# Earlier reload of the first normalised rows on the sync queue, and the tap multiplies of the short convolution on GpSimd

A Trainium2 kernel in raw Bass, reviewed for correctness before it was run.

## The reference

~~~python
import jax, jax.numpy as jnp
from jax import lax
import numpy as np
D_MODEL = 1024
BATCH = 1
SEQ = 1024
DEPTH = 1
DEC_BATCH = 8
DEC_SEQ = 16
PAST_LEN = 512
CHUNK = 64
Q_BLOCK = 128
N_HEADS = 8
QK_NOPE = 64
QK_ROPE = 32
V_HEAD = 64
Q_LORA = 256
KV_LORA = 128
ROPE_THETA = 10000.0
MLA_SCALE = (QK_NOPE + QK_ROPE) ** -0.5
CONV_WIDTH = 512
CONV_K = 3
MIX_WIDTH = N_HEADS * V_HEAD + CONV_WIDTH
IN_WIDTH = Q_LORA + KV_LORA + QK_ROPE + 3 * CONV_WIDTH
SPLITS = [Q_LORA, Q_LORA + KV_LORA, Q_LORA + KV_LORA + QK_ROPE,
          Q_LORA + KV_LORA + QK_ROPE + CONV_WIDTH, Q_LORA + KV_LORA + QK_ROPE + 2 * CONV_WIDTH]
N_MEM = 256
X_HEADS = 4
X_HEAD_DIM = D_MODEL // X_HEADS
X_SCALE = X_HEAD_DIM ** -0.5
N_GROUPS = 4
EXPERTS_PER_GROUP = 8
N_EXPERTS = N_GROUPS * EXPERTS_PER_GROUP
TOP_K = 2
D_EXPERT = 512
MOE_BLOCK = 128
ALPHA = (2 * DEPTH) ** 0.25
BETA = (8 * DEPTH) ** -0.25
LN_EPS = 1e-5
RMS_EPS = 1e-6
kernel_name = "hybrid_mla_shortconv_hiermoe_stream_step"
def layer_norm(x, g, b):
    xf = x.astype(jnp.float32)
    mu = xf.mean(-1, keepdims=True)
    var = jnp.square(xf - mu).mean(-1, keepdims=True)
    return ((xf - mu) * lax.rsqrt(var + LN_EPS) * g.astype(jnp.float32) + b.astype(jnp.float32)).astype(x.dtype)
def rms_norm(x, g):
    xf = x.astype(jnp.float32)
    return (xf * lax.rsqrt(jnp.mean(xf * xf, -1, keepdims=True) + RMS_EPS) * g.astype(jnp.float32)).astype(x.dtype)
def rope(x, pos):
    half = QK_ROPE // 2
    inv = ROPE_THETA ** (-jnp.arange(half, dtype=jnp.float32) / half)
    ang = pos.astype(jnp.float32)[:, None] * inv[None, :]
    ang = ang.reshape(ang.shape[0], *([1] * (x.ndim - 3)), half)
    cos, sin = jnp.cos(ang), jnp.sin(ang)
    xf = x.astype(jnp.float32)
    x1, x2 = xf[..., :half], xf[..., half:]
    return jnp.concatenate([x1 * cos - x2 * sin, x1 * sin + x2 * cos], -1).astype(x.dtype)
def mla_scores(qn, qr, kn, kr):
    s = jnp.einsum('bqhd,bkhd->bhqk', qn, kn) + jnp.einsum('bqhr,bkr->bhqk', qr, kr)
    return s.astype(jnp.float32) * MLA_SCALE
def mla_attend_prompt(qn, qr, kn, kr, v):
    B, S = qn.shape[:2]
    key_chunk = jnp.arange(S) // CHUNK
    def block(i):
        s0 = i * Q_BLOCK
        qn_b = lax.dynamic_slice_in_dim(qn, s0, Q_BLOCK, axis=1)
        qr_b = lax.dynamic_slice_in_dim(qr, s0, Q_BLOCK, axis=1)
        sc = mla_scores(qn_b, qr_b, kn, kr)
        q_chunk = (s0 + jnp.arange(Q_BLOCK)) // CHUNK
        sc = jnp.where(key_chunk[None, :] <= q_chunk[:, None], sc, -jnp.inf)
        p = jax.nn.softmax(sc, axis=-1).astype(v.dtype)
        return jnp.einsum('bhqk,bkhd->bqhd', p, v)
    out = lax.map(block, jnp.arange(S // Q_BLOCK))
    return out.transpose(1, 0, 2, 3, 4).reshape(B, S, N_HEADS * V_HEAD)
def mla_attend_all(qn, qr, kn, kr, v):
    B, S = qn.shape[:2]
    p = jax.nn.softmax(mla_scores(qn, qr, kn, kr), axis=-1).astype(v.dtype)
    return jnp.einsum('bhqk,bkhd->bqhd', p, v).reshape(B, S, N_HEADS * V_HEAD)
def token_mixer(x, pos, lat_past, kr_past, conv_past, lp):
    B, S, _ = x.shape
    proj = x @ lp['w_in']
    cq, ckv, kr, gb, gc, gv = jnp.split(proj, SPLITS, axis=-1)
    cq = rms_norm(cq, lp['q_norm_g'])
    ckv = rms_norm(ckv, lp['kv_norm_g'])
    kr = rope(kr, pos)
    q = (cq @ lp['w_uq']).reshape(B, S, N_HEADS, QK_NOPE + QK_ROPE)
    qn, qr = q[..., :QK_NOPE], rope(q[..., QK_NOPE:], pos)
    if lat_past is None:
        lat, kr_all = ckv, kr
    else:
        lat = jnp.concatenate([lat_past, ckv], axis=1)
        kr_all = jnp.concatenate([kr_past, kr], axis=1)
    kv = (lat @ lp['w_ukv']).reshape(B, lat.shape[1], N_HEADS, QK_NOPE + V_HEAD)
    kn, v = kv[..., :QK_NOPE], kv[..., QK_NOPE:]
    if lat_past is None:
        attn = mla_attend_prompt(qn, qr, kn, kr_all, v)
    else:
        attn = mla_attend_all(qn, qr, kn, kr_all, v)
    u = gc * gv
    if conv_past is None:
        u_all = jnp.pad(u, ((0, 0), (CONV_K - 1, 0), (0, 0)))
    else:
        u_all = jnp.concatenate([conv_past, u], axis=1)
    cw = lp['conv_w']
    conv = cw[0] * u_all[:, 0:S]
    for k in range(1, CONV_K):
        conv = conv + cw[k] * u_all[:, k:k + S]
    y_conv = gb * conv
    out = jnp.concatenate([attn, y_conv], axis=-1) @ lp['w_out']
    return out, ckv, kr, u_all[:, -(CONV_K - 1):]
def memory_kv(mem, w_xk, w_xv):
    B = mem.shape[0]
    mk = (mem @ w_xk).reshape(B, N_MEM, X_HEADS, X_HEAD_DIM)
    mv = (mem @ w_xv).reshape(B, N_MEM, X_HEADS, X_HEAD_DIM)
    return mk, mv
def cross_attend(x, mk, mv, w_xq, w_xo):
    B, S, _ = x.shape
    q = (x @ w_xq).reshape(B, S, X_HEADS, X_HEAD_DIM)
    sc = jnp.einsum('bqhd,bmhd->bhqm', q, mk).astype(jnp.float32) * X_SCALE
    p = jax.nn.softmax(sc, axis=-1).astype(mv.dtype)
    o = jnp.einsum('bhqm,bmhd->bqhd', p, mv).reshape(B, S, D_MODEL)
    return o @ w_xo
def hier_moe(x, lp):
    shp = x.shape
    xt = x.reshape(-1, shp[-1])
    T = xt.shape[0]
    TK = T * TOP_K
    logits_g = (xt @ lp['w_router_group']).astype(jnp.float32) + lp['b_router_group'].astype(jnp.float32)
    p_g = jax.nn.softmax(logits_g, axis=-1)
    g = jnp.argmax(logits_g, axis=-1)
    rows = jnp.arange(T)
    pg = p_g[rows, g]
    logits_e = (xt @ lp['w_router_expert']).astype(jnp.float32).reshape(T, N_GROUPS, EXPERTS_PER_GROUP)
    logits_e = logits_e + lp['b_router_expert'].astype(jnp.float32)
    le = logits_e[rows, g]
    top_v, top_i = lax.top_k(le, TOP_K)
    gate = (jax.nn.softmax(top_v, axis=-1) * pg[:, None]).reshape(-1)
    eid = (g[:, None] * EXPERTS_PER_GROUP + top_i).reshape(-1)
    tok = jnp.repeat(rows, TOP_K)
    order = jnp.argsort(eid, stable=True)
    se, stok, sgate = eid[order], tok[order], gate[order]
    counts = jnp.zeros((N_EXPERTS,), jnp.int32).at[eid].add(1)
    starts = jnp.cumsum(counts) - counts
    padded = (counts + MOE_BLOCK - 1) // MOE_BLOCK * MOE_BLOCK
    pends = jnp.cumsum(padded)
    pstarts = pends - padded
    dest = pstarts[se] + jnp.arange(TK) - starts[se]
    n_blocks = -(-TK // MOE_BLOCK) + N_EXPERTS
    P = n_blocks * MOE_BLOCK
    buf_tok = jnp.zeros((P,), jnp.int32).at[dest].set(stok)
    buf_gate = jnp.zeros((P,), jnp.float32).at[dest].set(sgate)
    block_e = jnp.minimum(jnp.searchsorted(pends, jnp.arange(n_blocks) * MOE_BLOCK, side='right'), N_EXPERTS - 1)
    w_g, w_u, w_d = lp['w_exp_gate'], lp['w_exp_up'], lp['w_exp_down']
    def expert_block(args):
        e, toks, wts = args
        xb = xt[toks]
        h = jax.nn.silu(xb @ w_g[e]) * (xb @ w_u[e])
        return (h @ w_d[e]) * wts[:, None].astype(xt.dtype)
    yb = lax.map(expert_block, (block_e, buf_tok.reshape(n_blocks, MOE_BLOCK), buf_gate.reshape(n_blocks, MOE_BLOCK)))
    out = jnp.zeros_like(xt).at[buf_tok].add(yb.reshape(P, shp[-1]))
    return out.reshape(shp)
def encoder_layer(x, pos, mk, mv, lat_past, kr_past, conv_past, lp):
    a, lat_new, kr_new, conv_new = token_mixer(x, pos, lat_past, kr_past, conv_past, lp)
    x = layer_norm(ALPHA * x + a, lp['ln1_g'], lp['ln1_b'])
    x = layer_norm(ALPHA * x + cross_attend(x, mk, mv, lp['w_xq'], lp['w_xo']), lp['ln2_g'], lp['ln2_b'])
    x = layer_norm(ALPHA * x + hier_moe(x, lp), lp['ln3_g'], lp['ln3_b'])
    return x, lat_new, kr_new, conv_new
def setup_inputs(seed: int = 0) -> dict:
    key = jax.random.key(seed)
    ks = iter(jax.random.split(key, 40))
    def nrm(shape, scale=1.0):
        return jax.random.normal(next(ks), shape, jnp.float32) * scale
    L = DEPTH
    D = D_MODEL
    return {
        'x_prompt': nrm((BATCH, SEQ, D)),
        'x_sample': nrm((DEC_BATCH, DEC_SEQ, D)),
        'cache_kv_latent': nrm((L, DEC_BATCH, PAST_LEN, KV_LORA)),
        'cache_k_rope': nrm((L, DEC_BATCH, PAST_LEN, QK_ROPE)),
        'cache_conv': nrm((L, DEC_BATCH, CONV_K - 1, CONV_WIDTH)),
        'cache_mem_k': nrm((L, DEC_BATCH, N_MEM, X_HEADS, X_HEAD_DIM)),
        'cache_mem_v': nrm((L, DEC_BATCH, N_MEM, X_HEADS, X_HEAD_DIM), BETA),
        'mem_prompt': nrm((BATCH, N_MEM, D)),
        'w_in': nrm((L, D, IN_WIDTH), D ** -0.5),
        'q_norm_g': 1.0 + nrm((L, Q_LORA), 0.02),
        'kv_norm_g': 1.0 + nrm((L, KV_LORA), 0.02),
        'w_uq': nrm((L, Q_LORA, N_HEADS * (QK_NOPE + QK_ROPE)), Q_LORA ** -0.5),
        'w_ukv': nrm((L, KV_LORA, N_HEADS * (QK_NOPE + V_HEAD)), KV_LORA ** -0.5),
        'conv_w': nrm((L, CONV_K, CONV_WIDTH), CONV_K ** -0.5),
        'w_out': nrm((L, MIX_WIDTH, D), MIX_WIDTH ** -0.5 * BETA),
        'ln1_g': 1.0 + nrm((L, D), 0.02),
        'ln1_b': nrm((L, D), 0.02),
        'w_xq': nrm((L, D, D), D ** -0.5),
        'w_xk': nrm((L, D, D), D ** -0.5),
        'w_xv': nrm((L, D, D), D ** -0.5 * BETA),
        'w_xo': nrm((L, D, D), D ** -0.5 * BETA),
        'ln2_g': 1.0 + nrm((L, D), 0.02),
        'ln2_b': nrm((L, D), 0.02),
        'w_router_group': nrm((L, D, N_GROUPS), D ** -0.5),
        'b_router_group': nrm((L, N_GROUPS), 0.01),
        'w_router_expert': nrm((L, D, N_GROUPS * EXPERTS_PER_GROUP), D ** -0.5),
        'b_router_expert': nrm((L, N_GROUPS, EXPERTS_PER_GROUP), 0.01),
        'w_exp_gate': nrm((L, N_EXPERTS, D, D_EXPERT), D ** -0.5),
        'w_exp_up': nrm((L, N_EXPERTS, D, D_EXPERT), D ** -0.5),
        'w_exp_down': nrm((L, N_EXPERTS, D_EXPERT, D), D_EXPERT ** -0.5 * BETA),
        'ln3_g': 1.0 + nrm((L, D), 0.02),
        'ln3_b': nrm((L, D), 0.02),
    }
def reference(x_prompt, x_sample, cache_kv_latent, cache_k_rope, cache_conv, cache_mem_k, cache_mem_v,
              mem_prompt, w_in, q_norm_g, kv_norm_g, w_uq, w_ukv, conv_w, w_out, ln1_g, ln1_b,
              w_xq, w_xk, w_xv, w_xo, ln2_g, ln2_b, w_router_group, b_router_group,
              w_router_expert, b_router_expert, w_exp_gate, w_exp_up, w_exp_down, ln3_g, ln3_b):
    pos_p = jnp.arange(x_prompt.shape[1])
    pos_s = cache_kv_latent.shape[2] + jnp.arange(x_sample.shape[1])
    xp, xs = x_prompt, x_sample
    lat_p, kr_p, conv_p, mk_p, mv_p = [], [], [], [], []
    lat_s, kr_s, conv_s = [], [], []
    for l in range(DEPTH):
        lp = dict(w_in=w_in[l], q_norm_g=q_norm_g[l], kv_norm_g=kv_norm_g[l], w_uq=w_uq[l], w_ukv=w_ukv[l],
                  conv_w=conv_w[l], w_out=w_out[l], ln1_g=ln1_g[l], ln1_b=ln1_b[l], w_xq=w_xq[l], w_xo=w_xo[l],
                  ln2_g=ln2_g[l], ln2_b=ln2_b[l], w_router_group=w_router_group[l],
                  b_router_group=b_router_group[l], w_router_expert=w_router_expert[l],
                  b_router_expert=b_router_expert[l], w_exp_gate=w_exp_gate[l], w_exp_up=w_exp_up[l],
                  w_exp_down=w_exp_down[l], ln3_g=ln3_g[l], ln3_b=ln3_b[l])
        mk, mv = memory_kv(mem_prompt, w_xk[l], w_xv[l])
        xp, lat_new, kr_new, conv_new = encoder_layer(xp, pos_p, mk, mv, None, None, None, lp)
        lat_p.append(lat_new); kr_p.append(kr_new); conv_p.append(conv_new); mk_p.append(mk); mv_p.append(mv)
        xs, lat_new, kr_new, conv_new = encoder_layer(xs, pos_s, cache_mem_k[l], cache_mem_v[l],
                                                      cache_kv_latent[l], cache_k_rope[l], cache_conv[l], lp)
        lat_s.append(lat_new); kr_s.append(kr_new); conv_s.append(conv_new)
    return (xp, xs, jnp.stack(lat_p), jnp.stack(kr_p), jnp.stack(conv_p), jnp.stack(mk_p), jnp.stack(mv_p),
            jnp.stack(lat_s), jnp.stack(kr_s), jnp.stack(conv_s))
_drawn_inputs = setup_inputs
def setup_inputs(seed=0):
    import zlib
    import numpy as np
    out = dict(_drawn_inputs(seed))
    spreads = {}
    factors = {'q_norm_g': 21.542,
     'b_router_group': 21.37,
     'b_router_expert': 15.986,
     'ln3_g': 7.669,
     'ln3_b': 8.024}
    for name, (base, spread) in spreads.items():
        noise = np.random.default_rng([zlib.crc32(name.encode()), seed]).standard_normal(out[name].shape)
        drawn = base * np.exp(spread * noise) if base else spread * noise
        out[name] = __import__('jax').numpy.asarray(drawn.astype(out[name].dtype))
    for name, factor in factors.items():
        out[name] = (out[name] * factor).astype(out[name].dtype)
    return out
~~~

## The kernel before

This version passed the check below.

Parts that the change does not touch are left out, as marked.

~~~python
import concourse.bass as bass
from concourse import mybir
from contextlib import ExitStack, contextmanager
def consts_table():
    import numpy as np
    p = np.arange(128)
    ident = np.eye(128, dtype=np.float32)
    tri = (p[:, None] < p[None, :]).astype(np.float32)
    ones = np.ones((128, 128), np.float32)
    half = 16
    inv = (np.float32(10000.0) ** (-np.arange(half, dtype=np.float32) / np.float32(half))).astype(np.float32)
    rope = np.zeros((128, 9, 64), np.float32)
    for t in range(9):
        pos = (t * 128 + p if t < 8 else 512 + p % 16).astype(np.float32)
        ang = pos[:, None] * inv[None, :]
        c, s = np.cos(ang).astype(np.float32), np.sin(ang).astype(np.float32)
        rope[:, t] = np.concatenate([c, c, -s, s], 1)
    iota = np.broadcast_to(p.astype(np.float32), (128, 128))
    slot = 2 * (128 * np.arange(9)[None, :, None] + p[:, None, None]) + np.arange(2)[None, None, :] + 1
    return np.ascontiguousarray(np.concatenate(
        [ident, tri, ones, rope.reshape(128, -1), iota, slot.reshape(128, -1).astype(np.float32)], 1), np.float32)
class Count:
    def __init__(self, name):
        self.name, self.fixed, self.local, self.turn = name, 0, 0, None
    def next(self, by=1):
        self.local += by
        return by
# ... lines 28 to 36 left out
def encoder_layer_kernel(nc, A, O):
    f32, f32r, i32, u32 = mybir.dt.float32, mybir.dt.float32r, mybir.dt.int32, mybir.dt.uint32
    ALU, ACT, AX = mybir.AluOpType, mybir.ActivationFunctionType, mybir.AxisListType
    ds = bass.ds
    P, D, NT, PT = 128, 1024, 9, 8
    NB, ROWS, PAST = 8, 16, 512
    H, DN, DR, DV = 8, 64, 32, 64
    HW = DN + DR
    QL, KL, CW = 256, 128, 512
    INW = QL + KL + DR + 3 * CW
    XH, XD, MEM = 4, 256, 256
    NG, EG, NE, FE = 4, 8, 32, 512
    KT = D // P
    ALPHA = 2.0 ** 0.25
    MLA_SCALE, X_SCALE = float(HW) ** -0.5, float(XD) ** -0.5
    ORDER = (2, 4, 6, 7, 5, 3, 1, 0)
    NORMS = 2 * NT
    LN_EPS, RMS_EPS = 1e-5, 1e-6
    FAR = -1e30
# ... lines 56 to 79 left out
    q_dram = nc.dram_tensor("q_rows", [NT * P, H * HW], f32).ap()
    u_dram = nc.dram_tensor("u_rows_prompt", [PT * P + 2, CW], f32).ap()
    us_dram = nc.dram_tensor("u_rows_sample", [NB, ROWS + 2, CW], f32).ap()
    gb_dram = nc.dram_tensor("gate_rows", [NT * P, CW], f32).ap()
    x1_dram = nc.dram_tensor("x1_rows", [NT * P, D], f32).ap()
    x2_dram = nc.dram_tensor("x2_rows", [NT * P, D], f32).ap()
    ye_dram = nc.dram_tensor("expert_rows", [2 * NT * P, D], f32).ap()
    ye_pairs = ye_dram.rearrange("(r k) d -> r k d", k=2)
    ctx = ExitStack()
    with ctx:
        def sb(name, shape, dt=f32):
            return ctx.enter_context(nc.sbuf_tensor(name, shape, dt))[tuple(slice(None) for _ in shape)]
        def sem(name):
            return ctx.enter_context(nc.semaphore(name))
# ... lines 94 to 98 left out
        with nc.sbuf_tensor("x_high0", [P, D], f32r) as first:
            x_high = [first[:, :]]
        conv_w = sb("conv_w_rows", [P, 3, CW])
        w_router = sb("w_router", [P, KT, NG + NE])
        b_router = sb("b_router", [P, NG + NE])
# ... lines 104 to 108 left out
        with nc.sbuf_tensor("x_high1", [P, D], f32r) as second:
# ... lines 110 to 126 left out
        ARENA, ROUNDED = 47872, 30720
        with nc.sbuf_tensor("arena", [P, ARENA], f32) as whole:
            arena = whole[:, :]
        with nc.sbuf_tensor("below", [P, 24576], f32) as lower:
            below = lower[:, :]
        LOWS = 39168 + 3 * D, 39168 + 7552
        x_low = []
        with nc.sbuf_tensor("below_lows", [P, LOWS[0]], f32), nc.sbuf_tensor("x_low0", [P, D], f32r) as first, \
                nc.sbuf_tensor("between_lows", [P, LOWS[1] - LOWS[0] - D], f32), nc.sbuf_tensor("x_low1", [P, D], f32r) as second:
            x_low += [first[:, :], second[:, :]]
        rounded = sb("rounded", [P, ROUNDED], f32r)
        beside = sb("beside", [P, ARENA - ROUNDED])
# ... lines 139 to 154 left out
        WA, KEEP = 0, 3 * KT * D
# ... lines 156 to 160 left out
        ATT = KEEP + 6400
        attn = area(ATT, PT, H * DV)
        VAL = ATT + 4096
        value = area(VAL, PT, H * DV)
        WORK = VAL + 4096
# ... lines 166 to 202 left out
        gain2 = area(46336, D)
        xa = [pair(43264, D)] + [pair(KEEP, D)] * 3
        oT = beside[:, ATT - ROUNDED:ATT - ROUNDED + NT * D].rearrange("p (t k c) -> p t k c", t=NT, k=KT)
        qxT_p, probs, probsT = area(40192, KT, 2 * P), pair(42240, D), area(44288, KT, 2 * P)
        q_sample, qxT_s = area(40192, D), conv_w[:, 0:2, :].rearrange("p a c -> p (a c)").rearrange("p (k c) -> p k c", k=KT)
        xr2, res2 = pair(KEEP, D), pair(26624, D)
        qx_b, px_b, pxT_b = area(28928, KT, 32), area(29184, MEM), area(29440, 2, P)
        x2T, po_b = area(29696, KT, P), area(28928 - 256, MEM)
        mk_b, mv_b, mkT_b = area(40192, 2, D), area(42240, 2, D), area(44288, KT, MEM)
        CH = 12
# ... lines 213 to 216 left out
        xg, yo = ([beside[:, at + u * D:at + (u + 1) * D] for u in (0, 1)] for at in (4 * D, 6 * D))
        hid = [conv_w[:, u, :] for u in (0, 1)]
        MORE = 2 * NT
        at = [36864]
# ... lines 221 to 250 left out
        SEQ, BY_PE = (0, 2, 1, 3, 4, 5, 6, 7, 8), (1, 3, 4, 5, 6, 7, 8)
        diag = [shift2[:, i * P:(i + 1) * P] for i in range(KT)] + [conv_w[:, 2, i * P:(i + 1) * P] for i in range(4)] + [conv_w[:, 1, i * P:(i + 1) * P] for i in range(2)]
        negmean, varsum = [s[:, 0:1] for s in (*rinv, sumsq[0])], [s[:, 0:1] for s in rsum]
        meanof = [s[:, 0:1] for s in negmax]
        T = [ctx.enter_context(nc.psum_tensor(f"T{u}", [P, 1024], f32)) for u in (0, 1)]
        M = [ctx.enter_context(nc.psum_tensor(f"M{u}", [P, 1024], f32)) for u in (0, 1)]
        consts_in, mem_in = sem("consts_in"), sem("mem_in")
        wxv_in, win_lo_in, win_hi_in = sem("wxv_in"), sem("win_lo_in"), sem("win_hi_in")
        mem_ps, mem_act, mem_dve, mem_out = sem("mem_ps"), sem("mem_act"), sem("mem_dve"), sem("mem_out")
        dve_step, pool_step = sem("dve_step"), sem("pool_step")
        waited = sem("waited")
        pads_zero = sem("pads_zero")
        x_in = [sem(f"x_in{u}") for u in (0, 1)]
        xT_ps, xT_ready = sem("xT_ps"), sem("xT_ready")
        latent_ps, conv_ps = sem("latent_ps"), sem("conv_ps")
# ... lines 266 to 281 left out
        mixTs_ps = sem("mixTs_ps")
        ln_in, conv_ready = sem("ln_in"), sem("conv_ready")
        conv_in = [sem(f"conv_in{u}") for u in (0, 1)]
        ring_in = [sem(f"ring_in{r}") for r in range(4)]
        w_used = sem("w_used")
        rowsT_ps, rows_high, rows_low, o_low, product_ps = (sem(n) for n in ("rowsT_ps", "rows_high", "rows_low", "o_low", "product_ps"))
        sum_done, var_ready, rstd_ready, norm_ready, logits_done = (
            sem(n) for n in ("sum_done", "var_ready", "rstd_ready", "norm_ready", "logits_done"))
        norm_out = [sem(f"norm_out{u}") for u in (0, 1)]
        probs_ready, probsT_first, probsT_second, av_ps, oT_first, oT_second = (
            sem(n) for n in ("probs_ready", "probsT_first", "probsT_second", "av_ps", "oT_first", "oT_second"))
# ... lines 293 to 315 left out
        LAST_TILE = [(PT, 0, PT // 2)]
        LAST_OF_FOURS = [(PT, 0, PT // 4)]
        GB, GC, GV = QL + KL + DR, QL + KL + DR + CW, QL + KL + DR + 2 * CW
        def in_turn(tiles, first, second):
            for n, tile in enumerate(tiles):
                first(*tile)
                if n > 0:
                    second(*tiles[n - 1])
            second(*tiles[-1])
        @block.sync
        def _(sp):
# ... lines 327 to 337 left out
            for u in (0, 1):
                sp.dma_start(x_a[u], x_p[u * P:(u + 1) * P, :]).then_inc(x_in[u], 16)
            w_gates = w_in_rows[:, :, GC:INW]
            for k in range(6):
# ... lines 342 to 376 left out
                    else:
                        sp.dma_start(u_dram[ds(t * P + 2, P), :], us[u]).then_inc(u_out[u], 16)
                for t, u, n in tiles:
                    sp.wait_ge(q_turned, t + 1)
                    sp.dma_start(q_dram[ds(t * P, P), :], qrow[u]).then_inc(q_out[u], 16)
            with sp.Fori(0, 3) as j:
                for t, u, n in two(j):
                    sp.wait_ge(xT_ps, t + 1)
                    sp.dma_start(x_a[u], x_p[ds((t + 2) * P, P), :]).then_inc(x_in[u], 16)
                store_rows(two(j))
            sp.wait_ge(xT_ps, 7)
            sp.dma_start(x_a[0], x_s).then_inc(x_in[0], 16)
            store_rows(two(3))
            store_rows(LAST_TILE)
            for u, uses in ((0, 5), (1, 4)):
                sp.wait_ge(q_out[u], 16 + 16 * uses)
                sp.wait_ge(lat_out[u], 32 + 32 * uses)
                sp.wait_ge(u_out[u], 16 + 16 * uses)
                sp.wait_ge(gb_out[u], 16 + 16 * uses)
            sp.wait_ge(conv_ps, NT)
            sp.dma_start(shift2, A["ln2_b"].to_broadcast([P, D])).then_inc(consts_in, 16)
            for k in range(3):
                sp.dma_start(conv_w[:, k, :], A["conv_w"][0, k:k + 1, :].to_broadcast([P, CW])).then_inc(consts_in, 16)
            q_heads = q_dram[0:PT * P, :].rearrange("(i p) c -> p i c", p=P)
            w_ukv_cols = A["w_ukv"].rearrange("l p c -> (l p) c")
            def load_head(h, u):
                sp.dma_start(qh[u], q_heads[:, :, ds(h * HW, HW)]).then_inc(head_in[u], 16)
                sp.dma_start(wk[u], w_ukv_cols[:, ds(h * (DN + DV), DN)]).then_inc(head_in[u], 16)
            load_head(0, 0)
            load_head(1, 1)
            w_out_rows, w_xq_rows, w_xo_rows = by_rows("w_out"), by_rows("w_xq"), by_rows("w_xo")
            for k in range(KT):
                sp.dma_start(w_out_raw[k], w_out_rows[:, k, :]).then_inc(win_lo_in, 16)
            sp.dma_start(q_s, q_dram[PT * P:, :].rearrange("p (h c) -> p h c", h=H)).then_inc(sq_in, 16)
            sp.dma_start(lat_all, cache_lat).then_inc(cache_in[0], 16)
            sp.dma_start(lat_new[0:ROWS, :, :], lat_s.rearrange("(b r) c -> r b c", r=ROWS)).then_inc(sq_in, 16)
            sp.wait_ge(edge_out, 16 * (2 + NB))
            sp.dma_start(conv_p, u_dram[PT * P:PT * P + 2, :]).then_inc(edge_out, 16)
            sp.dma_start(conv_s, us_dram[:, ROWS:, :]).then_inc(edge_out, 16)
            with sp.Fori(0, 3) as j:
                for h, u, n in two(j):
                    sp.wait_ge(kT_ps, h + 3)
                    load_head(h + 2, u)
            sp.wait_ge(kT_ps, 2 + H)
            sp.dma_start(kr_all[:, DN:].rearrange("p (b c) -> p b c", b=NB), cache_kr).then_inc(cache_in[1], 16)
            def load_conv(t):
                w = (t + 1) % 2
                cv = (cv0, cv1)[w]
                if t > 1:
                    sp.wait_ge(conv_ready, t - 1)
                for k in range(3):
                    sp.dma_start(cv[:, k, :], u_dram[t * P + k:(t + 1) * P + k, :]).then_inc(conv_in[w], 16)
                sp.dma_start(cv[:, 3, :], gb_dram[t * P:(t + 1) * P, :]).then_inc(conv_in[w], 16)
            def load_x(t):
                if t > 1:
                    sp.wait_ge(norm_out[t % 2], 16 * (t // 2))
                sp.dma_start(xr[t % 2], tokens(x_p, x_s, t)).then_inc(x_in[t % 2], 16)
            def store_x1(t):
                sp.wait_ge(norm_ready, t + 1)
                sp.dma_start(x1_dram[t * P:(t + 1) * P, :], xr[t % 2]).then_inc(norm_out[t % 2], 16)
            sp.wait_ge(o_done, 2 + PT * H)
            for t in range(4):
                load_conv(t)
            sp.wait_ge(mixTs_ps, 1)
            load_x(0)
            for dst, name in ((gain1, "ln1_g"), (shift1, "ln1_b")):
                sp.dma_start(dst, A[name].to_broadcast([P, D])).then_inc(ln_in, 16)
            load_x(1)
            for k in range(6):
                sp.dma_start(wq_raw[k][0], w_xq_rows[:, k, :]).then_inc(ring_in[wq_raw[k][1]], 16)
            for t in range(PT - 1):
                if t + 4 < PT:
                    load_conv(t + 4)
                store_x1(t)
                load_x(t + 2)
            def load_xa(t, into):
                sp.wait_ge(norm_out[t % 2], 16 * (t // 2 + 1))
                sp.dma_start(into[t % 2], x1_dram[t * P:(t + 1) * P, :]).then_inc(x_in[t % 2], 16)
            sp.wait_ge(conv_ready, PT)
            for t in (0, 1):
                load_xa(t, xa[0])
            for k in (6, 7):
                sp.wait_ge(w_low, 2 * KT + k - 5)
                sp.dma_start(wq_raw[k][0], w_xq_rows[:, k, :]).then_inc(ring_in[wq_raw[k][1]], 16)
            store_x1(PT - 1)
            sp.wait_ge(rows_low, NT)
            sp.dma_start(gain2, A["ln2_g"].to_broadcast([P, D])).then_inc(ln_in, 16)
            store_x1(PT)
            for t in (2, 3):
                load_xa(t, xa[1])
            sp.wait_ge(w_low, 3 * KT)
            for k in range(4):
                sp.dma_start(wo_raw[k][0], w_xo_rows[:, k, :]).then_inc(ring_in[wo_raw[k][1]], 16)
            for t in range(4, NT):
                sp.wait_ge(rowsT_ps, NT + t - 1)
                load_xa(t, xa[t // 2 if t < PT else 1])
            for k in range(4, KT):
                sp.wait_ge(w_low, 3 * KT + k - 3)
                sp.dma_start(wo_raw[k][0], w_xo_rows[:, k, :]).then_inc(ring_in[wo_raw[k][1]], 16)
            def load_x1(t):
                if t > 1:
                    sp.wait_ge(norm_out[t % 2], 16 * (5 - t % 2 + t // 2))
                    sp.wait_ge(rowsT_ps, 2 * NT + t - 1)
                sp.dma_start(xr2[t % 2], x1_dram[t * P:(t + 1) * P, :]).then_inc(x_in[t % 2], 16)
            def store_x2(t):
                sp.wait_ge(norm_ready, NT + t + 1)
                sp.dma_start(x2_dram[t * P:(t + 1) * P, :], xr2[t % 2]).then_inc(norm_out[t % 2], 16)
            def load_mk(b):
                sp.dma_start(mk_b, cache_mk[b]).then_inc(mk_in, 16)
            def load_mv(b):
                sp.dma_start(mv_b, cache_mv[b]).then_inc(mv_in, 16)
            sp.wait_ge(rowsT_ps, NT + NT)
            for t in (0, 1):
                load_x1(t)
            sp.wait_ge(pT_ps, PT * H + PT + 1)
            load_mk(0)
            load_mv(0)
            for t in range(PT):
                if t > 0:
                    sp.wait_ge(sxo_ps, t)
                    load_mv(t)
                if t < PT - 1:
                    sp.wait_ge(mkT_ps, 2 * t + 2)
                    load_mk(t + 1)
                if t > 0:
                    store_x2(t - 1)
                    load_x1(t + 1)
            def load_half(e, g):
                for src, c in ((w_gate, 0), (w_up, FE)):
                    sp.dma_start(w_raw[g][:, :, c:c + FE],
                                 src[ds(e, 1), :, 4 * g:4 * g + 4, :].rearrange("e p k n -> p (e k) n")).then_inc(raw_in[g], 16)
            sp.wait_ge(o_low, 4)
            load_half(0, 0)
            sp.wait_ge(sxo_ps, NB)
            sp.wait_ge(o_low, NT)
            load_half(0, 1)
            store_x2(PT - 1)
            store_x2(PT)
            def load_down(e):
                sp.dma_start(w_raw[2], w_down[ds(e, 1), :, :, :].rearrange("e p k n -> p (e k) n")).then_inc(raw_in[2], 16)
            load_down(0)
# ... lines 518 to 551 left out
            sp.wait_ge(lat_out[1], 32 + 32 * 4)
            sp.wait_ge(norm_out[0], 16 * 10)
            sp.wait_ge(norm_out[1], 16 * 8)
        @block.tensor
        def _(pe):
# ... lines 557 to 570 left out
            BOTH = [(0, 512), (512, 1024)]
# ... lines 572 to 593 left out
            def project(tiles):
                for t, u, n in tiles:
                    pe.wait_ge(x_in[u], 16 * n + 16)
                    pe.wait_ge(q_rows, t + 1)
                    transposes(T[u], x_a[u], KT).then_inc(xT_ps, 1)
# ... lines 599 to 751 left out
            def turn_mix(t):
                u = t % 2
                pe.wait_ge(conv_ready, t + 1)
                if t == 0:
                    pe.wait_ge(sq_ready, 2 + 1)
# ... lines 757 to 762 left out
            def turn_x1(t, rows):
                u = t % 2
                pe.wait_ge(x_in[u], 16 * (2 * (5 - u) + t // 2 + 1))
                transposes(T[u], rows, KT).then_inc(rowsT_ps, 1)
            turn_mix(0)
            for t in range(NT):
# ... lines 769 to 777 left out
                for k in range(KT):
                    got = three_products(M[u], chunks(rows_hi[u]), chunks(rows_lo[u]), k)
                    if t == PT:
                        got.then_inc(w_used, 1)
                        if k in (1, 3):
                            turn_x1(1 - k // 2, xa[0][1 - k // 2])
                if t < PT:
                    got.then_inc(product_ps, 1)
# ... lines 786 to 824 left out
            for j in range(PT // 2):
# ... lines 826 to 829 left out
                if j < 3:
                    turn_x1(2 * j + 2, xa[j + 1][0])
                    turn_x1(2 * j + 3, xa[j + 1][1])
                else:
                    turn_x1(PT, xa[1][0])
                cross_scores(j)
                if j < 3:
# ... lines 837 to 960 left out
            for _ in range(20):
                nc.tensor.matmul(M[0][:, 0:512], sel_slot[:, 0, 0, :], sel_slot[:, 0, 0:4, :], start=True, stop=True)
            def split_product(out, x, w, c, first, last):
                for n, (xs, ws) in enumerate(((0, 0), (0, 1), (1, 0))):
                    got = nc.tensor.matmul(out, x[xs], (high, low)[ws](w)[:, c:c + 512], start=(first and n == 0), stop=(last and n == 2))
                return got
            def gate_up(b, u, ks):
# ... lines 968 to 1052 left out
        def _(act):
# ... lines 1054 to 1155 left out
            for t in range(NT):
# ... lines 1157 to 1162 left out
                if t == 5:
                    act.wait_ge(conv_ready, PT - 1)
                    for b in range(NB):
                        for k in range(3):
# ... lines 1167 to 1196 left out
            for j in range(PT // 2):
# ... lines 1198 to 1222 left out
                if j == 2:
                    act.wait_ge(norm_out[0], 16 * 5)
                    act.wait_ge(norm_out[1], 16 * 4)
                for u in (0, 1):
                    got = nc.scalar.copy(oT[:, 2 * j + u, 0:4, :], M[0][:, :].rearrange("p (k u c) -> p k u c", k=4, u=2)[:, :, u, :])
# ... lines 1228 to 1366 left out
        def _(dve):
# ... lines 1368 to 1388 left out
            def turn_rows(t, x, heads, rot):
# ... lines 1390 to 1395 left out
                nc.vector.tensor_tensor(b[:, :, 0:half], x[:, :, half:], msin, ALU.mult)
                nc.vector.tensor_tensor(b[:, :, half:], x[:, :, 0:half], sin, ALU.mult).then_inc(dve_step, step.next())
                dve.wait_ge(dve_step, step.value())
                return a, b
# ... lines 1400 to 1422 left out
            with dve.Fori(0, H // 2) as j, step.loop(j, 4 * PT, H // 2):
                for h, u, n in two(j):
                    dve.wait_ge(kT_ps, h + 3)
                    nc.vector.tensor_copy(kT[u][0:DN, :], M[1][0:DN, :]).then_inc(kT_ready, 1)
                    def row_max(n):
                        s, w = n % 2, (ORDER[n] + 1) * P
                        dve.wait_ge(s_ps, PT * h + n + 1)
                        nc.vector.memset(T[s][0:64, w - 64:w], FAR).then_inc(dve_step, step.next())
                        dve.wait_ge(dve_step, step.value())
                        nc.vector.tensor_reduce(negmax[s][:, 0:1], T[s][:, 0:w], AX.X, ALU.max, negate=True).then_inc(negmax_ready, 1)
# ... lines 1433 to 1439 left out
                    for n in range(PT):
# ... lines 1441 to 1443 left out
                        dve.wait_ge(o_done, PT * h + n + 1)
                        nc.vector.reciprocal(rinv[s][:, 0:1], rsum[s][:, 0:1]).then_inc(dve_step, step.next())
                        if n + 2 < PT:
                            row_max(n + 2)
# ... lines 1448 to 1457 left out
            for b in range(NB):
# ... lines 1459 to 1461 left out
                dve.wait_ge(sb_exp, b + 1)
                nc.vector.reciprocal(rinv[u][:, 0:1], rsum[u][:, 0:1]).then_inc(dve_step, step.next())
                dve.wait_ge(dve_step, step.value())
                nc.vector.tensor_scalar(p_b[u], p_b[u], rinv[u][:, 0:1], None, ALU.mult).then_inc(sb_p, 1)
# ... lines 1466 to 1471 left out
            def add_rows(n, u, x, r):
                nc.vector.scalar_tensor_tensor(r[u], x[u], ALPHA, M[u][:, :], ALU.mult, ALU.add).then_inc(sum_done, 1)
                dve.wait_ge(sum_done, n + 1)
                nc.vector.bn_stats(stats[u][:, 0:6], r[u][:, 0:512])
                nc.vector.bn_stats(stats[u][:, 6:12], r[u][:, 512:]).then_inc(dve_step, step.next())
                dve.wait_ge(dve_step, step.value())
                dve.sem_inc(waited, 1)
                nc.vector.bn_aggr(moments[u][:, :], stats[u][:, :]).then_inc(var_ready, 1)
            def norm_rows(n, u, x, r, gain, shift):
                dve.wait_ge(var_ready, n + 1)
                nc.vector.scalar_tensor_tensor(r[u], r[u], moments[u][:, 0:1], gain, ALU.subtract, ALU.mult).then_inc(dve_step, step.next())
                dve.wait_ge(dve_step, step.value())
                dve.wait_ge(rstd_ready, n + 1)
# ... lines 1485 to 1493 left out
            def add_first(t):
                dve.wait_ge(x_in[t % 2], 16 * (5 - t % 2 + t // 2 + 1))
                if t < PT:
                    dve.wait_ge(product_ps, t + 1)
# ... lines 1498 to 1523 left out
            for j in range(PT // 2):
# ... lines 1525 to 1533 left out
                for u in (0, 1):
                    dve.wait_ge(exp_done, 2 + PT * H + 2 * j + u + 1)
                    nc.vector.reciprocal(xsum[u][:, :], xsum[u][:, :]).then_inc(dve_step, step.next())
                    dve.wait_ge(dve_step, step.value())
                    weights = probs[u].rearrange("p (h m) -> p h m", h=XH)
# ... lines 1539 to 1547 left out
                if j == 2:
                    dve.wait_ge(norm_out[0], 16 * 5)
                    dve.wait_ge(norm_out[1], 16 * 4)
                for u in (0, 1):
                    got = nc.vector.tensor_copy(oT[:, 2 * j + u, 4:8, :], M[1][:, :].rearrange("p (k u c) -> p k u c", k=4, u=2)[:, :, u, :])
                got.then_inc(oT_second, 1)
            nc.vector.memset(qx_b, 0.0).then_inc(dve_step, step.next())
            dve.wait_ge(dve_step, step.value())
            dve.wait_ge(qT_ready, H + 17 + 1)
# ... lines 1557 to 1560 left out
            def then(ins):
                ins.then_inc(dve_step, step.next())
                dve.wait_ge(dve_step, step.value())
            def wide(x, *shape):
                return x.unsqueeze(len(x.shape)).to_broadcast([P, *shape])
            def first_largest(values, nt, n, best, first, scratch, pick):
                then(nc.vector.tensor_reduce(best, values, AX.X, ALU.max))
                then(nc.vector.tensor_tensor(scratch, values, wide(best, nt, n), ALU.is_equal))
                then(nc.vector.scalar_tensor_tensor(scratch, scratch, -64.0, iota[:, 0:n].unsqueeze(1).to_broadcast([P, nt, n]),
                                                    ALU.mult, ALU.add))
                then(nc.vector.tensor_reduce(first, scratch, AX.X, ALU.min))
                then(nc.vector.tensor_tensor(pick, scratch, wide(first, nt, n), ALU.is_equal))
            def pick_experts(tiles, nt):
                lg, le = logits[:, tiles, 0:NG], logits[:, tiles, NG:].rearrange("p t (g e) -> p t g e", g=NG)
                best, v1, v2, d2 = (x[:, tiles] for x in (r_best, r_v1, r_v2, r_d2))
                first = [r_first[:, i, tiles] for i in range(3)]
                s4, group, gd = (x[:, tiles, :] for x in (r_s4, r_group, r_gd))
                l8, s8, pick1, pick2 = (x[:, tiles, :] for x in (r_le, r_s8, r_pick1, r_pick2))
                dve.wait_ge(logits_done, 2 + tiles.stop)
                first_largest(lg, nt, NG, best, first[0], s4, group)
                nc.vector.tensor_tensor(gd, lg, wide(best, nt, NG), ALU.subtract).then_inc(softmax_in, 1)
                then(nc.vector.tensor_tensor(r_all[:, tiles], le, wide(group, nt, NG, EG), ALU.mult))
                then(nc.vector.tensor_reduce(l8, r_all[:, tiles].rearrange("p t g e -> p t e g"), AX.X, ALU.add))
                first_largest(l8, nt, EG, v1, first[1], s8, pick1)
                then(nc.vector.scalar_tensor_tensor(l8, pick1, FAR, l8, ALU.mult, ALU.add))
                first_largest(l8, nt, EG, v2, first[2], s8, pick2)
                nc.vector.tensor_tensor(d2, v2, v1, ALU.subtract).then_inc(softmax_in, 1)
                for k, pick in ((0, pick1), (1, pick2)):
# ... lines 1589 to 1604 left out
            for t in range(NT):
# ... lines 1606 to 1618 left out
                else:
# ... lines 1620 to 1622 left out
                    dve.wait_ge(w_used, 3 * KT)
                dve.wait_ge(x_in[u], 16 * (3 * (5 - u) + t // 2 + 1))
                add_rows(NT + t, u, xr2, res2)
                if 0 < t < PT:
# ... lines 1627 to 1757 left out
            def centre_gain(p):
                u, t = p % 2, SEQ[p]
                then(nc.vector.tensor_scalar(meanof[u], moments[u][:, 0:1], -1.0 / D, None, ALU.mult))
                nc.vector.scalar_tensor_tensor(yk[t][:, 1, :], xl[t], meanof[u], M[0][:, :], ALU.add, ALU.mult).then_inc(dve_step, step.next())
            def scale_shift(p):
                u, t = p % 2, SEQ[p]
                dve.wait_ge(rstd_ready, NORMS + p + 1)
                nc.vector.scalar_tensor_tensor(xl[t], yk[t][:, 1, :], rstd[u][:, 0:1], M[1][:, :], ALU.mult, ALU.add).then_inc(y_ready, 1)
            sum_rows(0)
            for p in range(PT):
                sum_rows(p + 1)
                if p == 1:
                    dve.wait_ge(gates_ready, NT + 2)
                if p > 0:
                    shift_of(p - 1)
                if p > 2:
                    add_shift(p - 3)
                add_eps(p)
            centre_gain(PT - 1)
            add_eps(PT)
            centre_gain(PT)
            dve.wait_ge(dve_step, step.value())
            add_shift(PT - 3)
            add_shift(PT - 2)
            scale_shift(PT - 1)
            scale_shift(PT)
        @block.gpsimd
        def _(pool):
            step = Count("pool")
            nc.gpsimd.memset(minus_half[:, :], -0.5)
            nc.gpsimd.memset(zero_row[:, :], 0.0)
            pool.wait_ge(mem_ps, 6)
            nc.gpsimd.memset(krpad[0][:, 0:DN], 0.0)
            nc.gpsimd.memset(krpad[1][:, 0:DN], 0.0).then_inc(pads_zero, 1)
            pool.wait_ge(pads_zero, 1)
            def inverse_root(out, x, eps):
                pool.sem_inc(waited, 1)
                nc.gpsimd.tensor_scalar(x, x, eps, None, ALU.add).then_inc(pool_step, step.next())
                pool.wait_ge(pool_step, step.value())
                return nc.gpsimd.tensor_tensor(out, x, minus_half[:, 0:x.shape[1]], ALU.pow)
            def latents(tiles):
                for t, u, n in tiles:
                    pool.wait_ge(sumsq_ready, t + 1)
                    inverse_root(rrms[u][:, :], sumsq[u][:, :], RMS_EPS).then_inc(rrms_ready, 1)
            with pool.Fori(0, PT // 2) as j, step.loop(j, 2, PT // 2):
                latents(two(j))
            latents(LAST_TILE)
            pool.wait_ge(kT_ps, 2 + H)
            pool.wait_ge(o_done, 2 + PT * H)
            nc.gpsimd.memset(kr_all[:, 0:DN], 0.0)
            for u in (0, 1):
                got = nc.gpsimd.memset(krTb[u][0:DN, :], 0.0)
            got.then_inc(pads_zero, 1)
            pool.wait_ge(consts_in, 16 * 11)
            def convolve(t):
                w = (t + 1) % 2
                cv = (cv0, cv1)[w]
                pool.wait_ge(conv_in[w], 64 * (t // 2 + 1) if t < PT else 64 * 4 + 16 * (3 * NB + 1))
                if t > 3:
                    pool.wait_ge(rowsT_ps, t - 3)
                out = conv_rows[t % 4]
                nc.gpsimd.tensor_tensor(cv[:, 0:3, :], cv[:, 0:3, :], conv_w[:, :, :], ALU.mult).then_inc(pool_step, step.next())
                pool.wait_ge(pool_step, step.value())
                nc.gpsimd.tensor_tensor(out, cv[:, 0, :], cv[:, 1, :], ALU.add).then_inc(pool_step, step.next())
                pool.wait_ge(pool_step, step.value())
                nc.gpsimd.tensor_tensor(out, out, cv[:, 2, :], ALU.add).then_inc(pool_step, step.next())
                pool.wait_ge(pool_step, step.value())
                nc.gpsimd.tensor_tensor(out, out, cv[:, 3, :], ALU.mult).then_inc(conv_ready, 1)
            def deviation(n, u):
                pool.wait_ge(var_ready, n + 1)
                inverse_root(rstd[u][:, :], moments[u][:, 1:2], LN_EPS).then_inc(rstd_ready, 1)
            for t in range(4):
                convolve(t)
            for t in range(PT):
                deviation(t, t % 2)
                if t + 4 < NT:
                    convolve(t + 4)
            deviation(PT, 0)
            def out_low(t):
                pool.wait_ge(rows_high, 2 * NT + t + 1)
                nc.gpsimd.tensor_tensor(rows_lo[t % 2], oT[:, t, :, :].rearrange("p k c -> p (k c)"), rows_hi[t % 2].bitcast(f32),
                                        ALU.subtract).then_inc(o_low, 1)
            out_low(0)
            for t in range(PT):
                if t < PT - 1:
                    out_low(t + 1)
                else:
                    nc.gpsimd.memset(xg[0], 0.0)
                    nc.gpsimd.memset(xg[1], 0.0)
                deviation(NT + t, t % 2)
            out_low(PT)
            deviation(NT + PT, 0)
            pool.wait_ge(norm_out[0], 16 * 10)
            pool.wait_ge(norm_out[1], 16 * 8)
            pool.wait_ge(routes_ready, 1)
            def gather(column, u):
                pool.sem_inc(waited, 1)
                nc.gpsimd.indirect_dma_start(out=xg[u], out_offset=None, in_=x2_dram,
                                             in_offset=bass.IndirectOffsetOnAxis(ap=route_tok[:, column:column + 1], axis=0),
                                             bounds_check=NT * P - 1, oob_is_err=False).then_inc(xg_in[u], 16)
            def scatter(b, column, u):
                pool.wait_ge(ye_rows, b + 1)
                pool.sem_inc(waited, 1)
                nc.gpsimd.indirect_dma_start(out=ye_dram, out_offset=bass.IndirectOffsetOnAxis(ap=route_out[:, column:column + 1], axis=0),
                                             in_=yo[u], in_offset=None, bounds_check=2 * NT * P - 1,
                                             oob_is_err=False).then_inc(ye_out[u], 16)
            gather(0, 0)
            gather(1, 1)
            for b in range(NE):
                if b + 2 < NE:
                    pool.wait_ge(xgT_ps, b + 1)
                    gather(b + 2, b % 2)
                if b > 1:
                    scatter(b - 2, b - 2, b % 2)
            for b in (NE - 2, NE - 1):
                scatter(b, b, b % 2)
            pool.wait_ge(plan_ready, 1)
            more = pool.value_load(plan[0:1, MORE:MORE + 1], min_val=0, max_val=MORE)
            with pool.Fori(0, MORE) as i:
                with pool.If(i < more):
                    pool.wait_ge(routes_ready, i + 2)
                    gather(NE, 0)
                    scatter(i + NE, NE, 0)
            pool.wait_ge(ln_in, 48 + 16 * (NT + 2))
            def inverse_deviation(p):
                u = p % 2
                pool.wait_ge(softmax_in, 6 + p + 1)
                if p > 1:
                    pool.wait_ge(normed3, p - 1)
                nc.gpsimd.tensor_tensor(rstd[u][:, :], moments[u][:, 1:2], minus_half[:, 0:1], ALU.pow).then_inc(rstd_ready, 1)
            def times_gain(p):
                t = SEQ[p]
                pool.wait_ge(normed3, p + 1)
                nc.gpsimd.tensor_tensor(xl[t], xl[t], gain3, ALU.mult).then_inc(gain3_done, 1)
            inverse_deviation(0)
            for p in range(PT - 1):
# ... lines 1894 to 1897 left out
_INS = ['x_prompt', 'x_sample', 'cache_kv_latent', 'cache_k_rope', 'cache_conv', 'cache_mem_k', 'cache_mem_v',
        'mem_prompt', 'w_in', 'q_norm_g', 'kv_norm_g', 'w_uq', 'w_ukv', 'conv_w', 'w_out', 'ln1_g', 'ln1_b',
        'w_xq', 'w_xk', 'w_xv', 'w_xo', 'ln2_g', 'ln2_b', 'w_router_group', 'b_router_group',
        'w_router_expert', 'b_router_expert', 'w_exp_gate', 'w_exp_up', 'w_exp_down', 'ln3_g', 'ln3_b']
_OUTS = [('y_prompt', (1, 1024, 1024)), ('y_sample', (8, 16, 1024)), ('new_kv_latent_prompt', (1, 1, 1024, 128)),
# ... lines 1903 to 1906 left out
def kernel(**inputs):
# ... lines 1908 to 1913 left out
    for name in _INS:
        a = _np.ascontiguousarray(inputs[name])
        arrays[f"in_{name}"] = a
        ins[name] = nc.dram_tensor(f"in_{name}", a.shape, _mybir.dt.from_np(a.dtype), kind="ExternalInput").ap()
    arrays["in_tables"] = consts_table()
    ins["tables"] = nc.dram_tensor("in_tables", arrays["in_tables"].shape, _mybir.dt.float32, kind="ExternalInput").ap()
    for name, shape in _OUTS:
        outs[name] = nc.dram_tensor(f"out_{name}", shape, _mybir.dt.float32, kind="ExternalOutput").ap()
# ... lines 1922 to 1925 left out
~~~

## The change

The first two tiles of `x1_dram` are fetched back into `xa[0]` one loop trip earlier, as soon as the convolution scratch they land in is free. The tensor engine then finds them resident when it interleaves their transposes with the last tile's output product. On GpSimd, the three-tap weight multiply is issued as three row-wide products instead of one 3-D operation, with the last one carrying the step increment.

~~~diff
--- before.py
+++ after.py
@@ -433,8 +433,11 @@
                 sp.dma_start(xr[t % 2], tokens(x_p, x_s, t)).then_inc(x_in[t % 2], 16)
             def store_x1(t):
                 sp.wait_ge(norm_ready, t + 1)
                 sp.dma_start(x1_dram[t * P:(t + 1) * P, :], xr[t % 2]).then_inc(norm_out[t % 2], 16)
+            def load_xa(t, into):
+                sp.wait_ge(norm_out[t % 2], 16 * (t // 2 + 1))
+                sp.dma_start(into[t % 2], x1_dram[t * P:(t + 1) * P, :]).then_inc(x_in[t % 2], 16)
             sp.wait_ge(o_done, 2 + PT * H)
             for t in range(4):
                 load_conv(t)
             sp.wait_ge(mixTs_ps, 1)
@@ -448,14 +451,12 @@
                 if t + 4 < PT:
                     load_conv(t + 4)
                 store_x1(t)
                 load_x(t + 2)
-            def load_xa(t, into):
-                sp.wait_ge(norm_out[t % 2], 16 * (t // 2 + 1))
-                sp.dma_start(into[t % 2], x1_dram[t * P:(t + 1) * P, :]).then_inc(x_in[t % 2], 16)
-            sp.wait_ge(conv_ready, PT)
-            for t in (0, 1):
-                load_xa(t, xa[0])
+                if t == PT - 3:
+                    sp.wait_ge(conv_ready, PT)
+                    for first in (0, 1):
+                        load_xa(first, xa[0])
             for k in (6, 7):
                 sp.wait_ge(w_low, 2 * KT + k - 5)
                 sp.dma_start(wq_raw[k][0], w_xq_rows[:, k, :]).then_inc(ring_in[wq_raw[k][1]], 16)
             store_x1(PT - 1)
@@ -1815,9 +1816,11 @@
                 pool.wait_ge(conv_in[w], 64 * (t // 2 + 1) if t < PT else 64 * 4 + 16 * (3 * NB + 1))
                 if t > 3:
                     pool.wait_ge(rowsT_ps, t - 3)
                 out = conv_rows[t % 4]
-                nc.gpsimd.tensor_tensor(cv[:, 0:3, :], cv[:, 0:3, :], conv_w[:, :, :], ALU.mult).then_inc(pool_step, step.next())
+                for k in range(3):
+                    got = nc.gpsimd.tensor_tensor(cv[:, k, :], cv[:, k, :], conv_w[:, k, :], ALU.mult)
+                got.then_inc(pool_step, step.next())
                 pool.wait_ge(pool_step, step.value())
                 nc.gpsimd.tensor_tensor(out, cv[:, 0, :], cv[:, 1, :], ALU.add).then_inc(pool_step, step.next())
                 pool.wait_ge(pool_step, step.value())
                 nc.gpsimd.tensor_tensor(out, out, cv[:, 2, :], ALU.add).then_inc(pool_step, step.next())
~~~

## The check

The check is the build for the chip, then a run in the instruction-level simulator with its race detector on. The run must end, and the outputs must be finite and agree with the reference within bounds. The ways it can end:

A. it passes
B. a data race: two accesses to the same memory (SBUF, PSUM or DRAM) that nothing orders, a PSUM bank conflict among them
C. a semaphore race: a wait that different increments can meet, or an increment or clear that is not ordered with a wait and can change what the wait sees
D. deadlock or hang: instructions wait on each other for ever, whether the build finds the cycle, the simulator stops, or the run times out
E. NaN or inf turns up in an output or on the way
F. wrong values: finite, but they differ from the reference by more than the check allows
G. a read of memory that was never written or still holds another tile's data, or an access out of bounds
H. the build refuses the kernel: no space, an operand or instruction that the hardware rules do not allow, or a check of the builder such as low-precision accumulation
I. the chip stops the program with an error

## The review, before the run

**Order of increments on `x_in[0]` (riskiest).** Five projection loads come first, then `load_x(0,2,4,6)`, which makes nine. The old order then ran `load_x(8)` as the 10th and `load_xa(0)` as the 11th. The reload now sits after `load_x(7)` at `t == PT - 3`, so `load_xa(0)` is the 10th and `load_x(8)` the 11th.

`add_first(8)` waits for `16 * (5 - 0 + 4 + 1)` = 160. The reload alone now meets that wait, so it no longer proves that `xr[0]` holds tile 8.

The read needs another ordering, and there is one. For `t == PT` the tensor engine calls `turn_x1(0, …)` at `k == 3`. That call waits for `16 * (2 * 5 + 0 + 1)` = 176, which needs all eleven loads. Only afterwards does it issue the products for `k` = 4 to 7, each with `got.then_inc(w_used, 1)`.

`product_ps` is incremented only `if t < PT`, so DVE can learn that `M[0]` is complete only from the final `w_used`. The addition reads `x[u]` and `M[u]` in one instruction, behind that increment. The chain is `load_x(8)` → PE wait at 176 → `w_used` → DVE. What orders DVE behind `w_used` for this tile lies in omitted lines, but the unchanged kernel needs it.

**`x_in[1]`.** The order is unchanged: `load_x(7)` is the 8th (128) and `load_xa(1)` the 9th (144, which `turn_x1(1)` waits for). The two can now be in flight together while `add_first(7)` waits for 128. The Trainium skill's DMA page warns that two transfers in flight on one semaphore can fill each other's count on silicon.

The passing version already had this pattern. `load_x(8)` and `load_xa(0)` were issued on the SP queue with no completion between them, and a DVE wait at 160 sat between the two. The check therefore accepts same-queue transfers in that form. Unlike that old case, `add_first(7)` has no later PE wait behind it.

**Later counts.** `turn_x1(2)` waits for 12 loads and `load_x1(0)` is the 16th, both as before.

**Deadlock.** At SP trip 5 the wait `conv_ready >= 8` needs `convolve(7)`, which Pool issues after `deviation(3)`. `store_x1(5)` already needed `norm_ready` 6, and so `deviation(5)`, which Pool issues after both `convolve(7)` and `convolve(8)`. The wait is already met. PE's wait for 176 needs `load_x(8)`, which needs tile 6 normalised; that depends only on earlier products.

**Space of `xa[0]`.** It covers words 43264 to 45312, 2048 words, the size of one `cv` buffer. The guard `conv_ready >= PT` is kept and fits `cv0`, whose last user is tile 7. Tile 8 uses `cv1`. `x_low0` ends at 43264 and `x_low1` starts at 46720. `xr` and the residual rows were still live at the old position, so they cannot overlap this space. A buffer that dies exactly between `norm_ready` 6 and 7 could be hidden in the omitted layout, but the explicit guard argues against it.

**DRAM.** `load_xa` waits for `norm_out[u] >= 16`, so `store_x1(0)` and `store_x1(1)` have landed.

**GpSimd split.** The three products touch disjoint rows `cv[:, k, :]`, each in place with identical patterns. Only the third increments `pool_step`, by the one `step.next()` it had before. The adds wait for it. Pool is in order, and each core reads only its own partitions, so the cross-core hazard on the skill's GPSIMD page does not arise. The initial `minus_half` memset already relies on a later instruction's increment in the same way. Arithmetic is unchanged.

**Python.** `load_xa` is defined before use, and `got`, `k` and `first` are local.

Least trust: `add_first(8)`, whose own `x_in` wait no longer covers its operand, and next the shared count at `add_first(7)`.

Chances: A 0.70, B 0.14, C 0.08, D 0.02, E 0.01, F 0.02, G 0.01, H 0.01, I 0.01.

Forecast: A

## The result

The version failed with a semaphore race.

~~~text
SemaphoreRace: DVE (I-11176) waits for semaphore $114 x_in1 >= 128, which can be met by SP (I-381) (incremented it to 128) and also by SP (I-386) (incremented it to 144): on hardware the wait may pass after either.
~~~

## The repair

A later version passed the same check. Against the failing version:

~~~diff
--- before.py
+++ after.py
@@ -449,19 +449,20 @@
                 sp.dma_start(wq_raw[k][0], w_xq_rows[:, k, :]).then_inc(ring_in[wq_raw[k][1]], 16)
             for t in range(PT - 1):
                 if t + 4 < PT:
                     load_conv(t + 4)
                 store_x1(t)
                 load_x(t + 2)
                 if t == PT - 3:
                     sp.wait_ge(conv_ready, PT)
                     for first in (0, 1):
-                        load_xa(first, xa[0])
+                        sp.wait_ge(norm_out[first], 16)
+                        sp.dma_start(xa[0][first], x1_dram[first * P:(first + 1) * P, :]).then_inc(mem_in, 16)
             for k in (6, 7):
                 sp.wait_ge(w_low, 2 * KT + k - 5)
                 sp.dma_start(wq_raw[k][0], w_xq_rows[:, k, :]).then_inc(ring_in[wq_raw[k][1]], 16)
             store_x1(PT - 1)
             sp.wait_ge(rows_low, NT)
             sp.dma_start(gain2, A["ln2_g"].to_broadcast([P, D])).then_inc(ln_in, 16)
             store_x1(PT)
             for t in (2, 3):
                 load_xa(t, xa[1])
@@ -757,19 +758,22 @@
                     pe.wait_ge(sq_ready, 2 + 1)
                 if t > 1:
                     pe.wait_ge(rows_high, t - 1)
                     pe.wait_ge(rows_low, t - 1)
                 if t < PT:
                     transposes(T[u], attn[:, t, :], 4)
                 transposes(T[u][:, 512:], conv_rows[t % 4], 4).then_inc(rowsT_ps, 1)
             def turn_x1(t, rows):
                 u = t % 2
-                pe.wait_ge(x_in[u], 16 * (2 * (5 - u) + t // 2 + 1))
+                if t < 2:
+                    pe.wait_ge(mem_in, 64)
+                else:
+                    pe.wait_ge(x_in[u], 16 * (2 * (5 - u) + t // 2))
                 transposes(T[u], rows, KT).then_inc(rowsT_ps, 1)
             turn_mix(0)
             for t in range(NT):
                 u = t % 2
                 if t < PT:
                     turn_mix(t + 1)
                 pe.wait_ge(rows_high, t + 1)
                 pe.wait_ge(rows_low, t + 1)
                 if t == 0:
@@ -1616,19 +1620,19 @@
                     nc.vector.tensor_reduce(negmax[0][:, 0:1], T[1][:, 0:MEM], AX.X, ALU.max, negate=True).then_inc(sb_negmax, 1)
                     dve.wait_ge(sb_exp, NB + b + 1)
                     nc.vector.reciprocal(rinv[b % 2][:, 0:1], rsum[0][:, 0:1]).then_inc(sb_p, 1)
                     dve.wait_ge(product_ps, PT + t + 1)
                 else:
                     add_logits(PT - 1)
                     pick_experts(slice(0, PT), PT)
                     split_gate_up(0, range(5))
                     dve.wait_ge(w_used, 3 * KT)
-                dve.wait_ge(x_in[u], 16 * (3 * (5 - u) + t // 2 + 1))
+                dve.wait_ge(x_in[u], 16 * (3 * (5 - u) + t // 2))
                 add_rows(NT + t, u, xr2, res2)
                 if 0 < t < PT:
                     add_logits(t - 1)
                 norm_rows(NT + t, u, xr2, res2, gain2, shift2).then_inc(norm_ready, 1)
             slots = slot_id.rearrange("p t k -> p k t")
             def find_slots(tiles, nt, part, out):
                 hot, rank = r_hot[:, :, tiles, :], r_rank[:, :, tiles]
                 dve.wait_ge(rank_ps, part + 1)
                 counted = (T[1][:, 0:PT * NE], T[1][:, 512:512 + NE])[part].rearrange("p (t e) -> p t e", e=NE)
~~~

## Which parts matter

Each of these was run through the same check:

- only the part of the repair at lines 458 to 458 (from `load_xa(first, xa[0])`) of the failing version: deadlocked ("DeadlockException: Deadlock detected! / simulate(): machine quiescent with 51 timeline(s) still parked — deadlock: /   core 0 I-11189: parked on SemWait { wait: SyncWait { sync_type: semaphore, id: 122, ant_name: Some("w_high"), wait_mode: sem_ge_imm, wait_value: Some(19), wait_reg: None }, receive_overhead_ns: 7 }")
- only the part of the repair at lines 766 to 766 (from `pe.wait_ge(x_in[u], 16 * (2 * (5 - u) + t // 2 + 1))`) of the failing version: failed with a semaphore race, as before
- only the part of the repair at lines 1625 to 1625 (from `dve.wait_ge(x_in[u], 16 * (3 * (5 - u) + t // 2 + 1))`) of the failing version: failed with a semaphore race, as before
- the repair without its part at lines 458 to 458 (from `load_xa(first, xa[0])`) of the failing version: failed with a semaphore race, as before
- the repair without its part at lines 766 to 766 (from `pe.wait_ge(x_in[u], 16 * (2 * (5 - u) + t // 2 + 1))`) of the failing version: deadlocked ("DeadlockException: Deadlock detected! / simulate(): machine quiescent with 51 timeline(s) still parked — deadlock: /   core 0 I-11189: parked on SemWait { wait: SyncWait { sync_type: semaphore, id: 122, ant_name: Some("w_high"), wait_mode: sem_ge_imm, wait_value: Some(19), wait_reg: None }, receive_overhead_ns: 7 }")
- the repair without its part at lines 1625 to 1625 (from `dve.wait_ge(x_in[u], 16 * (3 * (5 - u) + t // 2 + 1))`) of the failing version: deadlocked ("DeadlockException: Deadlock detected! / simulate(): machine quiescent with 12 timeline(s) still parked — deadlock: /   core 0 I-11335: parked on SemWait { wait: SyncWait { sync_type: semaphore, id: 113, ant_name: Some("x_in0"), wait_mode: sem_ge_imm, wait_value: Some(256), wait_reg: None }, receive_overhead_ns: 7 }")

## Why

**The fault.** The change puts `load_xa(1)` soon after `load_x(7)` on the sync queue, in the same loop trip. Both raise `x_in[1]`, while DVE still has to wait for the value between them.

Count `x_in[1]`:
- The projection makes four loads: one up front and three from `sp.Fori(0, 3)`. That gives 64.
- `load_x(1)`, `load_x(3)`, `load_x(5)` and `load_x(7)` bring it to 80, 96, 112 and 128.
- `load_xa(1)` brings it to 144.

`add_first(7)` waits for `16 * (5 - 1 + 3 + 1)` = 128. The message names exactly these values: 128 from I-381 and 144 from I-386. The numbers fit too. After the transfer of `load_x(7)` come the `conv_ready` wait, a `norm_out` wait, a transfer, a `norm_out` wait and a transfer, which is five more instructions.

Between the two transfers SP waits only for `conv_ready >= 8`, `norm_out[0] >= 16` and `norm_out[1] >= 16`. The first comes from Pool's `convolve(7)`. The other two come from the stores of tiles 0 and 1. None of them depends on DVE having passed its wait for 128. `store_x1(5)`, earlier in the same trip, proves only `norm_ready >= 6`. So SP may raise the semaphore towards 144 while DVE's wait is still open.

Before the change `store_x1(6)`, with `norm_ready >= 7`, stood between the two. Whether that wait ordered them depends on whether DVE runs `add_first(7)` before `norm_rows(6)`. The DVE loop is left out, so this part is not settled.

**The repair.** The part at line 458 removes the race. The two early reloads now raise `mem_in` instead of `x_in`. The next rise of `x_in[1]` is then `load_xa(3)`, behind `store_x1(PT)` and `norm_ready >= 9`, which DVE gives only after `add_first(7)`. This is real ordering, so it cures the fault. It also makes `load_x(8)` the tenth load on `x_in[0]` again, so the 160 in `add_first(8)` once more means tile 8. Without this part the race stays. The other two parts, each alone, leave it as well.

Those two adjust the waits: each `x_in` is now one load lower, and `turn_x1(0)` and `turn_x1(1)` have to wait on `mem_in`.

*Line 766.* In code order PE reaches `turn_x1(1, …)` in the last tile at `k` = 1, before the products for `k` = 2 to 7. With the old formula it waits for 144, while `x_in[1]` stands at 128. SP's next rise, `load_xa(3)`, comes after `store_x1(PT)`. That store needs tile 8 normalised, hence the products that PE has not issued. PE waits for SP, and SP waits through DVE for PE. The two runs that have the part at line 458 but not this one deadlock, and the message shows another of the parked waits, `w_high` 19; who raises `w_high` is not printed.

*Line 1625.* DVE's wait for tile 0 of the second normalisation comes before its `norm_rows(NT)`. With the old formula it is `16 * (3 * 5 + 0 + 1)` = 256. The count reaches only 240: ten loads, `load_xa(2, 4, 6, 8)` and `load_x1(0)`. On SP `store_x2(0)`, which needs `norm_ready` 10, precedes `load_x1(2)`. DVE waits for SP, and SP for DVE; the tool shows the wait for `x_in0` 256 parked.

The three-way GpSimd multiply is untouched by the repair and has nothing to do with the failure.

**Not settled.** The earlier version put `load_xa(0)` (176) behind `load_x(8)` (160) with only the `conv_ready` wait and a `norm_out[0]` wait between them, neither of which needs DVE to have passed 160, and it passed. A DVE wait in the omitted lines may order that pair. Whether the failing version's 160/176 pair would also be reported is not run.

## On a chip

It could do harm. The Trainium skill's page "DMA: Bandwidth & Descriptors" says that two transfers in flight on one semaphore can fill each other's count, so DVE could pass 128 before all of `load_x(7)` has landed and add stale partitions of `xr[1]`. `add_first(7)` also waits for `product_ps`, which may often leave time enough, but nothing shown guarantees it.

## The review in hindsight

The review found the place and chose another letter. It wrote that `load_x(7)` and `load_xa(1)` "can now be in flight together while `add_first(7)` waits for 128", and gave C only 0.08.

The wrong step is "The check therefore accepts same-queue transfers in that form." It argued from the earlier pair on `x_in[0]` (160 and 176), assuming that nothing ordered that pair. The DVE code around it is left out, so the pass proved only that version's pair. The next sentence, "Unlike that old case, `add_first(7)` has no later PE wait behind it", already broke the analogy, but the forecast did not follow it.

The printed code was enough to put the new pair in doubt. Listing SP's waits between the two transfers gives `conv_ready`, `norm_out[0] >= 16` and `norm_out[1] >= 16`, none of which needs DVE to have passed 128. The same list for the old position contains `store_x1(6)`, whose `norm_ready` wait is among those that the move jumped over.

Least trust went first to `add_first(8)`, whose operand the review had already argued to be protected through PE and `w_used`. Protecting the data need not make the wait itself unambiguous. The closing of the GpSimd split and of the deadlock question was right.

## What to carry to other kernels

When a transfer moves earlier on its queue, list every wait it jumped over, and for each wait on its semaphore ask whether the next increment can now meet it too, before the transfers it counts have landed. A pair that passed in another place is no proof for the new one. Giving the early transfers another semaphore removed the ambiguity here, but every wait on the old semaphore that counted them has to be lowered or moved to the new one in the same edit: here two of the three repair parts did that, and leaving either out deadlocked. The waits on the new semaphore need the same question.
